# A change to a kernel

A Trainium2 kernel in Tile for eight cores. Each change is traced through the code before it is run; then its result is given, and at the end why.

## The inputs

From the reference program:

~~~python
D_MODEL = 1024
BATCH = 1
SEQ = 1024
DEPTH = 1
N_ATT_HEADS = 4
ATT_DK = 64
ATT_DV = 2 * ATT_DK
ATT_QK_W = N_ATT_HEADS * 2 * ATT_DK
ATT_V_W = N_ATT_HEADS * ATT_DV
Q_BLOCK = 128
CHUNK = 128
SGU_GROUPS = 4
SGU_GROUP_DIM = 128
SGU_W = SGU_GROUPS * SGU_GROUP_DIM
IN_W = 2 * ATT_QK_W + ATT_V_W + 2 * SGU_W
BRANCH_W = ATT_V_W + SGU_W
N_EXPERTS = 16
CAP_FACTOR = 2
D_FF_EXPERT = 2048
EPS = 1e-6
kernel_name = "hybrid_diffattn_sgu_ec_moe_encoder"
_drawn_inputs = setup_float32
def setup_float32(seed: int = 0) -> dict:
    key = jax.random.key(0)
    ks = jax.random.split(key, 24)
    f32 = jnp.float32
    L, D = DEPTH, D_MODEL
    nrm = lambda k, shape, scale: jax.random.normal(k, shape, f32) * scale
    return {
        "x": jax.random.normal(ks[0], (BATCH, SEQ, D), f32),
        "norm_mix_g": 1.0 + nrm(ks[1], (L, D), 0.02),
        "w_in": nrm(ks[2], (L, D, IN_W), D ** -0.5),
        "w_gate": nrm(ks[3], (L, D, 2 * D), D ** -0.5),
        "b_gate": nrm(ks[4], (L, 2 * D), 0.02),
        "lam_q1": nrm(ks[5], (L, ATT_DK), 0.1),
        "lam_k1": nrm(ks[6], (L, ATT_DK), 0.1),
        "lam_q2": nrm(ks[7], (L, ATT_DK), 0.1),
        "lam_k2": nrm(ks[8], (L, ATT_DK), 0.1),
        "subln_g": 1.0 + nrm(ks[9], (L, ATT_DV), 0.02),
        "sgu_ln_g": 1.0 + nrm(ks[10], (L, SGU_W), 0.02),
        "sgu_ln_b": nrm(ks[11], (L, SGU_W), 0.02),
        "sgu_w": nrm(ks[12], (L, SGU_GROUPS, CHUNK, CHUNK), CHUNK ** -0.5),
        "sgu_b": 1.0 + nrm(ks[13], (L, SGU_GROUPS, CHUNK), 0.02),
        "w_branch": nrm(ks[14], (L, BRANCH_W, D), (BRANCH_W // 2) ** -0.5),
        "w_out": nrm(ks[15], (L, D, D), D ** -0.5),
        "norm_ffn_g": 1.0 + nrm(ks[16], (L, D), 0.02),
        "w_router": nrm(ks[17], (L, D, N_EXPERTS), D ** -0.5),
        "w_e_gate": nrm(ks[18], (L, N_EXPERTS, D, D_FF_EXPERT), D ** -0.5),
        "w_e_up": nrm(ks[19], (L, N_EXPERTS, D, D_FF_EXPERT), D ** -0.5),
        "w_e_down": nrm(ks[20], (L, N_EXPERTS, D_FF_EXPERT, D), D_FF_EXPERT ** -0.5),
        "final_norm_g": 1.0 + nrm(ks[21], (D,), 0.02),
    }
def setup_float32(seed=0):
    import zlib
    import numpy as np
    out = dict(_drawn_inputs(seed))
    spreads = {}
    factors = {'b_gate': 8.0,
     'lam_q1': 8.0,
     'lam_k2': 3.091,
     'subln_g': 5.011,
     'sgu_ln_g': 6.726,
     'sgu_ln_b': 7.367,
     'sgu_b': 7.644,
     'norm_ffn_g': 4.49,
     'final_norm_g': 2.749}
    for name, (base, spread) in spreads.items():
        noise = np.random.default_rng([zlib.crc32(name.encode()), seed]).standard_normal(out[name].shape)
        drawn = base * np.exp(spread * noise) if base else spread * noise
        out[name] = __import__('jax').numpy.asarray(drawn.astype(out[name].dtype))
    for name, factor in factors.items():
        out[name] = (out[name] * factor).astype(out[name].dtype)
    return out
def setup_inputs():
    return {k: jnp.asarray(v).astype(jnp.bfloat16) for k, v in setup_float32(0).items()}
~~~

## The kernel

This version passes the check below.

~~~python
import numpy as np
import concourse.bass as bass
import concourse.tile as tile
from concourse import mybir
BF = mybir.dt.bfloat16
F16 = mybir.dt.float16
F32 = mybir.dt.float32
I32 = mybir.dt.int32
ACT = mybir.ActivationFunctionType
ALU = mybir.AluOpType
AX = mybir.AxisListType
G8 = [list(range(8))]
EPS = 1e-6
ALL = ("core_a", "core_b", "hbm")
def input_shard_spec():
    return {
        "x": (None, ALL, None),
        "w_e_gate": (None, ALL, None, None),
        "w_e_up": (None, ALL, None, None),
        "w_e_down": (None, ALL, None, None),
        "final_norm_g": (ALL,),
    }
def core_tables():
    pos = np.arange(1024, dtype=np.float32)
    r = np.arange(128, dtype=np.float32)
    aug = np.zeros((8, 3, 5, 1024), np.float16)
    bd = np.zeros((8, 128, 128), np.float16)
    for c in range(8):
        s = 2.0 ** (-2.0 * (c // 2 + 1))
        aug[c, 1, 0:2], aug[c, 2, 0:2] = -s * pos, 1.0
        aug[c, 0, 2:5] = 1.0
        aug[c, 1, 2], aug[c, 2, 2] = 1.0, s * pos
        aug[c, 1, 3], aug[c, 2, 3] = -1.0, -s * pos
        bd[c] = -s * np.abs(r[:, None] - r[None, :])
    return aug, bd
def sync_dep(tc, later, earlier):
    tc.add_manual_dep(
        later.ins, earlier.ins.name,
        mybir.DependencyInfo(mybir.DependencyClass.Sync, mybir.DependencyReason.DATA),
        reason="pace",
    )
def kernel(tc, ins, outs):
    nc = tc.nc
    out = outs[0]
    V, S, P, T = nc.vector, nc.scalar, nc.gpsimd, nc.tensor
    aug_np, bd_np = core_tables()
    augd = nc.inline_tensor(aug_np, name="augtab")
    bdd = nc.inline_tensor(bd_np, name="bdtab")
    cst = np.zeros((128, 1152 + 8), np.float16)
    cst[:, 0:128] = np.eye(128)
    cst[:, 128:1152] = np.arange(1024)[None, :]
    cst[:, 1152:1160] = np.arange(8)[None, :] * 128
    cstd = nc.inline_tensor(cst, name="csttab")
    colt = np.zeros((128, 8, 2), np.float16)
    colt[:, :, 0] = np.arange(128)[:, None]
    colt[:, :, 1] = 128 * np.arange(8)[None, :]
    coltd = nc.inline_tensor(colt, name="colttab")
    selt = np.zeros((6, 2, 128), np.float16)
    selt[0:3, 0], selt[3:6, 1] = 1.0, 1.0
    seld = nc.inline_tensor(selt, name="seltab")
    trid = nc.inline_tensor(np.triu(np.ones((128, 128), np.float16), 1), name="tritab")
    RING = 22
    ctx = []
    def pool(**kw):
        p = tc.tile_pool(**kw)
        ctx.append(p)
        return p.__enter__()
    cp = pool(name="const", bufs=1)
    wp = pool(name="wring", bufs=RING)
    sp = pool(name="scratch", bufs=1)
    ps_cm = tc.tile_pool(name="psum", bufs=1, space=bass.MemoryType.PSUM)
    psum = [ps_cm.__enter__()]
    def bank(shape, dt=F32, name="bk", tag="sm"):
        n = {"sm": 1, "av": 1, "s2": 2, "s1": 2, "big": 2}[tag]
        return psum[0].tile(shape, dt, name=name, tag=tag, bufs=n)
    rot = ["sm", "av", "s2", "s2"]
    rotc = [0]
    def sm(shape, dt=F32, name="smt", tag=None):
        if tag is None:
            tag = rot[rotc[0] % len(rot)]
            rotc[0] += 1
        return bank(shape, dt, name, tag)
    def big(shape, dt=F32, name="bigt"):
        return bank(shape, dt, name, "big")
    loads = []
    def wload(src, shape):
        t = wp.tile([128, 2048], BF, name="wchunk", tag="w")
        a, b = shape
        v = t[:].rearrange("p (a b) -> p a b", a=a)
        i = nc.sync.dma_start(out=v, in_=src)
        lag = 2 if len(loads) < 46 else 3
        if len(loads) >= lag:
            sync_dep(tc, i, loads[-lag])
        loads.append(i)
        return v
    ms = tc.manual_schedule()
    ms.__enter__()
    S.preload_act_table_set("natural_log_exp_and_others")
    xt = cp.tile([128, 1024], BF, name="xt")
    nc.sync.dma_start(out=xt[:], in_=ins["x"][0])
    cf = cp.tile([128, 256], F16, name="cf")
    S.dma_start(out=cf[:], in_=cstd[:, 0:256])
    vec = cp.tile([8, 128], BF, name="vec")
    S.dma_start(out=vec[:], in_=ins["norm_mix_g"].rearrange("o (k p) -> (o k) p", p=128))
    vecb = cp.tile([25, 128], BF, name="vecb")
    wz = cp.tile([128, 512], BF, name="wz")
    V.memset(wz[:], 0.0)
    epsc = cp.tile([128, 1], F32, name="epsc")
    V.memset(epsc[:], EPS)
    pid = nc.gpsimd.partition_id()
    id16 = cf[:, 0:128]
    iota128 = cf[:, 128:256]
    win = ins["w_in"][0]
    def colchunk(w, c0):
        return wload(w[:, c0:c0 + 256].rearrange("(k p) f -> p k f", p=128), (8, 256))
    wq = [colchunk(win, 256 * i) for i in range(4)]
    dp_cm = tc.tile_pool(name="dense", bufs=1)
    dp = dp_cm.__enter__()
    aug = dp.tile([128, 5, 1024], F16, name="aug")
    V.memset(aug[64:128, :, :], 0.0)
    vaug = dp.tile([128, 8, 132], F16, name="vaug")
    V.memset(vaug[:, :, 128:132], 1.0)
    qa1, qa2, kL, kR, kD = (aug[:, i, :] for i in range(5))
    bdiag = dp.tile([128, 128], F16, name="bdiag")
    P.dma_start(out=aug[64:67, :, :], in_=augd[bass.ds(pid, 1)].rearrange("o r v f -> (o r) v f"))
    P.dma_start(out=bdiag[:], in_=bdd[bass.ds(pid, 1)].rearrange("o p f -> (o p) f"))
    def late_loads():
        lamv = dp.tile([128, 4, 64], BF, name="lamv")
        for i, n in enumerate(["lam_q1", "lam_k1", "lam_q2", "lam_k2"]):
            nc.sync.dma_start(out=lamv[:, i, :], in_=ins[n][0, :].partition_broadcast(128))
        wr = cp.tile([128, 8, 16], BF, name="wr")
        nc.sync.dma_start(out=wr[:], in_=ins["w_router"][0].rearrange("(k p) e -> p k e", p=128))
        sel = cp.tile([6, 2, 128], F16, name="sel")
        nc.sync.dma_start(out=sel[:], in_=seld[:, :, :])
        tri = cp.tile([128, 128], F16, name="tri")
        nc.sync.dma_start(out=tri[:], in_=trid[:, :])
        colb0 = cp.tile([128, 8, 2], F16, name="colb0")
        nc.sync.dma_start(out=colb0[:], in_=coltd[:, :, :])
        return lamv, wr, sel, tri, colb0
    wus = [colchunk(win, 1536 + 256 * i) for i in range(4)]
    wq += [colchunk(win, 1024 + 256 * i) for i in range(2)]
    slg = dp.tile([128, 512], BF, name="slg")
    slb = dp.tile([128, 512], BF, name="slb")
    sbb = dp.tile([128, 512], BF, name="sbb")
    sw = dp.tile([128, 4, 128], BF, name="sw")
    nc.sync.dma_start(out=slg[:], in_=ins["sgu_ln_g"][0, :].partition_broadcast(128))
    nc.sync.dma_start(out=slb[:], in_=ins["sgu_ln_b"][0, :].partition_broadcast(128))
    nc.sync.dma_start(out=sw[:], in_=ins["sgu_w"][0].rearrange("g t s -> t g s"))
    nc.sync.dma_start(out=sbb[:], in_=ins["sgu_b"][0].rearrange("g t -> (g t)").partition_broadcast(128))
    P.dma_start(out=vecb[0:16, :], in_=ins["b_gate"].rearrange("o (k p) -> (o k) p", p=128))
    P.dma_start(out=vecb[16:24, :], in_=ins["norm_ffn_g"].rearrange("o (k p) -> (o k) p", p=128))
    P.dma_start(out=vecb[24:25, :], in_=ins["subln_g"][:, :])
    wg = [colchunk(ins["w_gate"][0], 256 * i) for i in range(8)]
    lamv, wr, sel, tri, colb0 = late_loads()
    wb = [colchunk(ins["w_branch"][0], 256 * i) for i in range(4)]
    wo = []
    for h in range(2):
        for c in range(2):
            wo.append(wload(ins["w_out"][0][512 * c:512 * c + 512, 512 * h:512 * h + 512].rearrange("(k p) f -> p k f", p=128), (4, 512)))
    iota1k = cp.tile([128, 1024], F16, name="iota1k")
    nc.sync.dma_start(out=iota1k[:], in_=cstd[:, 128:1152])
    gfb = cp.tile([128, 1024], BF, name="gfb")
    nc.sync.dma_start(out=gfb[:], in_=ins["norm_ffn_g"][0, :].partition_broadcast(128))
    glb = cp.tile([128, 128], BF, name="glb")
    nc.sync.dma_start(out=glb[:], in_=ins["final_norm_g"][:].partition_broadcast(128))
    def expert_loads(e):
        g, u, d = [], [], []
        for j in range(8):
            g.append(colchunk(ins["w_e_gate"][0, e], 256 * j))
            u.append(colchunk(ins["w_e_up"][0, e], 256 * j))
        for h in range(2):
            for j in range(4):
                d.append(wload(ins["w_e_down"][0, e][512 * j:512 * j + 512, 512 * h:512 * h + 512].rearrange("(k p) f -> p k f", p=128), (4, 512)))
        return g, u, d
    idb = cp.tile([128, 128], BF, name="idb")
    V.tensor_copy(idb[:], id16)
    idf = cp.tile([128, 128], F32, name="idf")
    V.tensor_copy(idf[:], id16)
    junk = cp.tile([128, 1024], F32, name="junk")
    ss = cp.tile([128, 1], F32, name="ss")
    S.activation(junk[:], xt[:], ACT.Square, accum_out=ss[:])
    rstd = cp.tile([128, 1], F32, name="rstd")
    def rsqrt_act(dst, src, n):
        S.activation(dst, src, ACT.Ln, bias=epsc[:], scale=1.0 / n)
        S.activation(dst, dst, ACT.Exp, scale=-0.5)
    rsqrt_act(rstd[:], ss[:], 1024.0)
    def rsqrt(dst, src, n):
        m = list(dst.shape)
        y, xh, t = (sp.tile(m, F32, name="rq%d" % i, tag="rq%d" % i, bufs=2) for i in range(3))
        V.tensor_scalar(xh[:], src, 1.0 / n, EPS, ALU.mult, ALU.add)
        V.tensor_scalar(y[:].bitcast(I32), xh[:].bitcast(I32), 1, None, ALU.arith_shift_right)
        V.tensor_scalar(y[:].bitcast(I32), y[:].bitcast(I32), -1, 0x5F3759DF, ALU.mult, ALU.add)
        V.tensor_scalar(xh[:], xh[:], -0.5, None, ALU.mult)
        for it in range(2):
            if m[1] == 1:
                V.scalar_tensor_tensor(t[:], y[:], xh[:], y[:], ALU.mult, ALU.mult)
            else:
                V.tensor_tensor(t[:], y[:], y[:], ALU.mult)
                V.tensor_tensor(t[:], t[:], xh[:], ALU.mult)
            V.scalar_tensor_tensor(dst if it == 1 else y[:], t[:], 1.5, y[:], ALU.add, ALU.mult)
    def warm(n, tag="s1"):
        wt = bank([128, 512], F32, "wt", tag)
        for _ in range(n):
            T.matmul(wt[:], wz[:, 0:128], wz[:], start=True, stop=True)
    warm(10)
    vcol = cp.tile([128, 33], F32, name="vcol")
    vps = sm([128, 8], BF, name="vps", tag="av")
    T.transpose(vps[:], vec[:], idb[0:8, 0:8])
    V.tensor_copy(vcol[:, 0:8], vps[:])
    xpt = []
    for h in range(2):
        xps = sm([128, 4, 128], BF, name="xps", tag="s2")
        for k in range(4):
            T.transpose(xps[:, k, :], xt[:, 512 * h + 128 * k:512 * h + 128 * k + 128], idb[:])
        xpt.append(xps)
    rbp = sm([128, 128], name="rbp", tag="sm")
    T.matmul(rbp[:], rstd[:].broadcast_to([128, 128]), idf[:], start=True, stop=True)
    RB = dp.tile([128, 128], F32, name="RB")
    V.tensor_copy(RB[:], rbp[:])
    hT = dp.tile([128, 8, 128], F16, name="hT")
    for k in range(8):
        V.scalar_tensor_tensor(hT[:, k, :], xpt[k // 4][:, k % 4, :], vcol[:, k:k + 1], RB[:], ALU.mult, ALU.mult)
    def projT(w2, tag=None):
        pt = sm([128, 4, 128], name="projT", tag=tag)
        for c in range(4):
            for k in range(8):
                T.matmul(pt[:, c, :], w2[c // 2][:, k, 128 * (c % 2):128 * (c % 2) + 128], hT[:, k, :], start=k == 0, stop=k == 7)
        return pt
    def projN(w2):
        pt = sm([128, 512], name="projN")
        for c in range(2):
            for k in range(8):
                T.matmul(pt[:, 256 * c:256 * c + 256], hT[:, k, :], w2[c][:, k, :], start=k == 0, stop=k == 7)
        return pt
    qs = dp.tile([64, 8, 128], F16, name="qs")
    ks = dp.tile([64, 8, 128], F16, name="ks")
    vs = dp.tile([128, 8, 128], F16, name="vs")
    pq = projT(wq[0:2])
    for c in range(2):
        S.activation(qs[:, c::2, :], pq[64 * c:64 * c + 64], ACT.Copy, scale=0.125)
    pk = projT(wq[2:4])
    for c in range(2):
        V.tensor_copy(ks[:, c::2, :], pk[64 * c:64 * c + 64])
    with tc.collective(replica_groups=G8, shared_outs=[qa1[0:64, :], kL[0:64, :]], sems=1) as cc:
        (r,) = cc.sems
        n = cc.remote_dma_broadcast_einops(qa1[0:64, :].rearrange("p (r f) -> p r f", r=8), qs[:], remote_sem=r, rearrange="R p S f -> S p R f")
        n += cc.remote_dma_broadcast_einops(kL[0:64, :].rearrange("p (r f) -> p r f", r=8), ks[:], remote_sem=r, rearrange="R p S f -> S p R f")
        cc.wait_inc(r, n, acquire=[qa1[0:64, :], kL[0:64, :]])
    pu = projT(wus[0:2])
    uT = dp.tile([128, 512], F32, name="uT")
    S.activation(uT[:], pu[:].rearrange("p c t -> p (c t)"), ACT.Gelu)
    pss = projN(wus[2:4])
    sg = dp.tile([128, 512], F32, name="sg")
    S.activation(sg[:], pss[:], ACT.Gelu)
    S.preload_act_table_set("exp_and_others")
    sguT = dp.tile([128, 4, 128], F16, name="sguT")
    def v_stage():
        pv = projN(wq[4:6])
        S.activation(vs[:, 0::2, :], pv[:].rearrange("p (h f) -> p h f", h=4), ACT.Copy)
        V.tensor_copy(vs[:, 1::2, :], vs[:, 0::2, :])
        with tc.collective(replica_groups=G8, shared_outs=[vaug[:, :, 0:128]], sems=1) as cc:
            (r,) = cc.sems
            n = cc.remote_dma_broadcast_einops(vaug[:, :, 0:128], vs[:], remote_sem=r, rearrange="R p S f -> S p R f")
            cc.wait_inc(r, n, acquire=[vaug[:, :, 0:128]])
    snt = dp.tile([128, 512], F16, name="sn")
    swT = dp.tile([128, 4, 128], BF, name="swT")
    st6 = dp.tile([128, 6], F32, name="st6")
    mv = dp.tile([128, 2], F32, name="mv")
    srs = dp.tile([128, 1], F32, name="srs")
    def sgu_a():
        V.bn_stats(st6[:], sg[:])
        V.bn_aggr(mv[:], st6[:])
        yield
        y, xh, t = (dp.tile([128, 1], F32, name="sq%d" % i) for i in range(3))
        V.tensor_scalar(xh[:], mv[:, 1:2], EPS, None, ALU.add)
        V.tensor_scalar(y[:].bitcast(I32), xh[:].bitcast(I32), 1, None, ALU.arith_shift_right)
        yield
        V.tensor_scalar(y[:].bitcast(I32), y[:].bitcast(I32), -1, 0x5F3759DF, ALU.mult, ALU.add)
        V.tensor_scalar(xh[:], xh[:], -0.5, None, ALU.mult)
        yield
        for it in range(2):
            V.scalar_tensor_tensor(t[:], y[:], xh[:], y[:], ALU.mult, ALU.mult)
            yield
            V.scalar_tensor_tensor(srs[:] if it else y[:], t[:], 1.5, y[:], ALU.add, ALU.mult)
            yield
        V.tensor_scalar(sg[:], sg[:], mv[:, 0:1], srs[:], ALU.subtract, ALU.mult)
        yield
        V.tensor_tensor(sg[:], sg[:], slg[:], ALU.mult)
        yield
        V.tensor_tensor(snt[:], sg[:], slb[:], ALU.add)
        while True:
            yield
    def sgu_b():
        swp = sm([128, 4, 128], BF, name="swp", tag="sm")
        for g in range(4):
            T.transpose(swp[:, g, :], sw[:, g, :], idb[:])
        S.activation(swT[:], swp[:], ACT.Copy)
    def sgu_c():
        zps = sm([128, 4, 128], name="zps", tag="sm")
        for g in range(4):
            T.matmul(zps[:, g, :], snt[:, 128 * g:128 * g + 128], swT[:, g, :], start=True, stop=True)
        zb = dp.tile([128, 512], F32, name="zb")
        V.tensor_tensor(zb[:], zps[:].rearrange("p g t -> p (g t)"), sbb[:], ALU.add)
        V.tensor_tensor(sguT[:].rearrange("p g t -> p (g t)"), zb[:], uT[:], ALU.mult)
    tg = dp.tile([128, 16, 128], F32, name="tg")
    def gate_pe(gi, tag="sm"):
        return gi, projT(wg[2 * gi:2 * gi + 2], tag=tag)
    def gate_act(gp):
        gi, pg = gp
        for c in range(4):
            m = 4 * gi + c
            S.activation(tg[:, m, :], pg[:, c, :], ACT.Tanh, bias=bgh[:, m:m + 1], scale=0.5)
    V.tensor_copy(qa2[0:64, :], qa1[0:64, :])
    V.tensor_copy(kD[0:64, :], kL[0:64, :])
    V.tensor_copy(kR[0:64, :], kL[0:64, :])
    oall = dp.tile([128, 8, 128], F32, name="oall")
    negm = dp.tile([128, 8], F16, name="negm")
    rden = dp.tile([128, 8], F32, name="rden")
    s1t, s2t, pTt = {}, {}, {}
    def att_a(j):
        s1 = s1t[j] = bank([128, 1024], F32, "s1", "s1")
        a, b = 128 * j, 128 * j + 128
        for c0 in (0, 512):
            lo, hi = c0, min(c0 + 512, a)
            if lo < hi:
                T.matmul(s1[:, lo:hi], qa1[:, a:b], kL[:, lo:hi], start=True, stop=True)
            lo, hi = max(c0, b), c0 + 512
            if lo < hi:
                T.matmul(s1[:, lo:hi], qa1[:, a:b], kR[:, lo:hi], start=True, stop=True)
            if c0 <= a < c0 + 512:
                T.matmul(s1[:, a:b], qa1[:, a:b], kD[:, a:b], start=True, stop=False)
                T.matmul(s1[:, a:b], id16, bdiag[:], start=False, stop=True)
        V.tensor_reduce(negm[:, j:j + 1], s1[:], axis=AX.X, op=ALU.max, negate=True)
    def att_m(j):
        s2t[j] = sm([128, 4, 128], name="s2", tag="s2")
        mr = s2t[j][64:65, 0, :]
        T.matmul(mr, negm[:, j:j + 1], id16, start=True, stop=True)
        S.activation(qa2[64:65, 128 * j:128 * j + 128], mr, ACT.Copy)
    def att_b(j):
        a, b = 128 * j, 128 * j + 128
        pT = pTt[j] = dp.tile([128, 8, 128], F16, name="pT", tag="pT", bufs=4)
        for h in range(2):
            s2 = s2t[j] if h == 0 else sm([128, 4, 128], name="s2", tag="s2")
            for kt in range(4 * h, 4 * h + 4):
                kk = slice(128 * kt, 128 * kt + 128)
                kv = kL if kt < j else (kR if kt > j else kD)
                T.matmul(s2[:, kt % 4, :], kv[:, kk], qa2[:, a:b], start=True, stop=kt != j)
                if kt == j:
                    T.matmul(s2[:, kt % 4, :], id16, bdiag[:], start=False, stop=True)
            S.activation(pT[:, 4 * h:4 * h + 4, :], s2[:], ACT.Exp)
    def att_c(j, tag="av"):
        av = sm([128, 132], name="avt", tag=tag)
        for kt in range(8):
            T.matmul(av[:, 0:129], pTt[j][:, kt, :], vaug[:, kt, 0:129], start=kt == 0, stop=kt == 7)
        V.reciprocal(rden[:, j:j + 1], av[:, 128:129])
        V.tensor_scalar(oall[:, j, :], av[:, 0:128], rden[:, j:j + 1], None, ALU.mult)
    bgh = cp.tile([128, 16], F32, name="bgh")
    subg = cp.tile([128, 1], F32, name="subg")
    def vecb_cols():
        vpb = sm([128, 26], BF, name="vpb", tag="sm")
        T.transpose(vpb[:, 0:25], vecb[:], idb[0:25, 0:25])
        V.tensor_copy(vcol[:, 8:33], vpb[:, 0:25])
        V.tensor_scalar(bgh[:], vcol[:, 8:24], 0.5, None, ALU.mult)
        V.tensor_scalar(subg[:], vcol[:, 32:33], 1.0 - 0.2, None, ALU.mult)
    nlam = dp.tile([128, 1], F32, name="nlam")
    wrf = cp.tile([128, 8, 16], F32, name="wrf")
    gq = []
    def lam_a():
        lj = dp.tile([128, 2, 64], F32, name="lj")
        V.tensor_tensor(lj[:], lamv[:, 0::2, :], lamv[:, 1::2, :], ALU.mult)
        l2 = dp.tile([128, 2], F32, name="l2")
        V.tensor_reduce(l2[:], lj[:], axis=AX.X, op=ALU.add)
        le = dp.tile([128, 2], F32, name="le")
        S.activation(le[:], l2[:], ACT.Exp)
        return le
    fill = {1: [sgu_b], 2: [vecb_cols], 3: [lambda: gq.append(gate_pe(0))], 5: [lambda: gq.append(gate_pe(1))], 7: [sgu_c]}
    LAG = 3
    sgen = sgu_a()
    att_a(0)
    next(sgen)
    att_a(1)
    next(sgen)
    for j in range(8):
        att_m(j)
        if j < 6:
            att_a(j + 2)
            next(sgen)
        att_b(j)
        if j == 0:
            v_stage()
        if gq:
            gate_act(gq.pop())
        if j >= LAG:
            att_c(j - LAG)
            next(sgen)
        for f in fill.get(j, []):
            f()
    att_c(5, "sm")
    att_c(6, "av")
    att_c(7, "sm")
    le = lam_a()
    V.scalar_tensor_tensor(nlam[:], le[:, 1:2], -0.2, le[:, 0:1], ALU.add, ALU.subtract)
    V.tensor_tensor(wrf[:], wr[:], vcol[:, 24:32].unsqueeze(2).broadcast_to([128, 8, 16]), ALU.mult)
    orecv = dp.tile([128, 8, 128], F32, name="orecv")
    with tc.collective(replica_groups=G8, shared_outs=[orecv[:]], sems=1) as cc:
        (r,) = cc.sems
        n = cc.remote_dma_broadcast_einops(orecv[:], oall[:], remote_sem=r, rearrange="R p S f -> S p R f")
        cc.wait_inc(r, n, acquire=[orecv[:]])
    g2 = gate_pe(2, "s2")
    gate_act(g2)
    g3 = gate_pe(3, "s2")
    gate_act(g3)
    msg = dp.tile([128, 8, 128], F32, name="msg")
    pysg = []
    for h in range(2):
        py = sm([128, 4, 128], name="py", tag=("sm", "av")[h])
        for c in range(4):
            w = wb[2 * h + c // 2]
            for k in range(4):
                T.matmul(py[:, c, :], w[:, 4 + k, 128 * (c % 2):128 * (c % 2) + 128], sguT[:, k, :], start=k == 0, stop=k == 3)
        pysg.append(py)
    warm(8)
    at = dp.tile([128, 4, 128], F32, name="at")
    V.scalar_tensor_tensor(at[:], orecv[:, 1::2, :], nlam[:], orecv[:, 0::2, :], ALU.mult, ALU.add)
    ass = dp.tile([128, 4], F32, name="ass")
    asj = dp.tile([128, 2, 128], F32, name="asj")
    for h in range(4):
        V.scalar_tensor_tensor(asj[:, 1, :], at[:, h, :], 1.0, at[:, h, :], ALU.mult, ALU.mult, accum_out=ass[:, h:h + 1])
    rsqrt(ass[:], ass[:], 128.0)
    at16 = dp.tile([128, 4, 128], F16, name="at16")
    V.tensor_tensor(at16[:], at[:], ass[:].unsqueeze(2).broadcast_to([128, 4, 128]), ALU.mult)
    for h in range(2):
        V.scalar_tensor_tensor(msg[:, 4 * h:4 * h + 4, :], tg[:, 8 + 4 * h:12 + 4 * h, :], 1.0, pysg[h][:], ALU.add, ALU.mult)
    atp = sm([128, 4, 128], F16, name="atp", tag="s2")
    for h in range(4):
        T.transpose(atp[:, h, :], at16[:, h, :], id16)
    attT = dp.tile([128, 4, 128], F16, name="attT")
    S.activation(attT[:], atp[:], ACT.Copy, scale=subg[:])
    mixT = dp.tile([128, 8, 128], F16, name="mixT")
    pys = []
    for h in range(2):
        py = sm([128, 4, 128], name="py", tag="s2")
        for c in range(4):
            w = wb[2 * h + c // 2]
            for k in range(4):
                T.matmul(py[:, c, :], w[:, k, 128 * (c % 2):128 * (c % 2) + 128], attT[:, k, :], start=k == 0, stop=k == 3)
        ya = dp.tile([128, 4, 128], F32, name="ya", tag="ya", bufs=2)
        V.scalar_tensor_tensor(ya[:], tg[:, 4 * h:4 * h + 4, :], 1.0, py[:], ALU.add, ALU.mult)
        V.tensor_tensor(mixT[:, 4 * h:4 * h + 4, :], ya[:], msg[:, 4 * h:4 * h + 4, :], ALU.add)
    x2 = cp.tile([128, 1024], F32, name="x2")
    ssq = dp.tile([128, 2], F32, name="ssq")
    x2T = dp.tile([128, 8, 128], F32, name="x2T")
    x2g = dp.tile([128, 1024], F32, name="x2g")
    h2b = cp.tile([128, 1024], BF, name="h2b")
    pos = [sm([128, 512], name="po", tag="s2"), sm([128, 512], name="po", tag="sm")]
    for kk in range(2):
        for h in range(2):
            for k in range(4 * kk, 4 * kk + 4):
                T.matmul(pos[h][:], mixT[:, k, :], wo[2 * h + kk][:, k % 4, :], start=k == 0, stop=k == 7)
    for h in range(2):
        hs = slice(512 * h, 512 * h + 512)
        V.scalar_tensor_tensor(x2[:, hs], pos[h][:], 0.5, xt[:, hs], ALU.mult, ALU.add)
        P.tensor_tensor(x2g[:, hs], x2[:, hs], gfb[:, hs], ALU.mult)
    lp = sm([128, 16], name="lp", tag="av")
    for h in range(2):
        hs = slice(512 * h, 512 * h + 512)
        S.activation(junk[:, hs], x2[:, hs], ACT.Square, accum_out=ssq[:, h:h + 1])
        xp = sm([128, 4, 128], name="xp", tag="s2")
        for k in range(4):
            T.transpose(xp[:, k, :], x2[:, 512 * h + 128 * k:512 * h + 128 * k + 128], idf[:])
        if h == 0:
            S.activation(x2T[:, 0:4, :], xp[:], ACT.Copy)
        else:
            V.tensor_copy(x2T[:, 4:8, :], xp[:])
    for k in range(8):
        T.matmul(lp[:], x2T[:, k, :], wrf[:, k, :], start=k == 0, stop=k == 7)
    warm(6)
    rs2 = cp.tile([128, 1], F32, name="rs2")
    V.tensor_tensor(rs2[:], ssq[:, 0:1], ssq[:, 1:2], ALU.add)
    rsqrt(rs2[:], rs2[:], 1024.0)
    nmx = dp.tile([128, 1], F32, name="nmx")
    V.tensor_reduce(nmx[:], lp[:], axis=AX.X, op=ALU.max, negate=True)
    V.tensor_tensor(nmx[:], nmx[:], rs2[:], ALU.mult)
    ex = dp.tile([128, 16], F32, name="ex")
    exs = dp.tile([128, 1], F32, name="exs")
    S.activation(ex[:], lp[:], ACT.Exp, bias=nmx[:], scale=rs2[:], accum_out=exs[:])
    rex = dp.tile([128, 1], F32, name="rex")
    V.reciprocal(rex[:], exs[:])
    aff = cp.tile([128, 16, 4], F32, name="aff")
    V.tensor_scalar(aff[:, :, 0], ex[:], rex[:], 1e-30, ALU.mult, ALU.max)
    ai = aff[:].bitcast(I32)
    V.tensor_scalar(ai[:, :, 1], ai[:, :, 0], 3, 1, ALU.bitwise_or, ALU.bitwise_xor)
    pcs = dp.tile([128, 16, 3], BF, name="pcs")
    res = dp.tile([128, 16], F32, name="res")
    V.tensor_copy(pcs[:, :, 0], aff[:, :, 1])
    V.tensor_tensor(res[:], aff[:, :, 1], pcs[:, :, 0], ALU.subtract)
    V.tensor_copy(pcs[:, :, 1], res[:])
    V.tensor_tensor(pcs[:, :, 2], res[:], pcs[:, :, 1], ALU.subtract)
    apT = sm([48, 128], BF, name="apT", tag="sm")
    T.transpose(apT[:], pcs[:].rearrange("p e f -> p (e f)"), idb[:])
    warm(4)
    affT = cp.tile([48, 128], BF, name="affT")
    V.tensor_scalar(ai[:, :, 3], ai[:, :, 1], 1, None, ALU.bitwise_or)
    V.tensor_scalar(ai[:, :, 2], ai[:, :, 1], 3, None, ALU.bitwise_xor)
    V.tensor_copy(affT[:], apT[:])
    S.activation(h2b[:], x2g[:], ACT.Copy, scale=rs2[:])
    affc = cp.tile([128, 8, 2, 4], F32, name="affc")
    affr = cp.tile([6, 8, 128], BF, name="affr")
    dp_cm.__exit__(None, None, None)
    ps_cm.__exit__(None, None, None)
    ps2_cm = tc.tile_pool(name="psum2", bufs=1, space=bass.MemoryType.PSUM, reuse_waits="tile")
    psum[0] = ps2_cm.__enter__()
    fp_cm = tc.tile_pool(name="ffn", bufs=1, reuse_waits="tile")
    fp = fp_cm.__enter__()
    h2all = fp.tile([128, 8, 1024], BF, name="h2all", tag="hx")
    x2r = fp.tile([128, 8, 128], F32, name="x2r")
    with tc.collective(replica_groups=G8, shared_outs=[affc[:], affr[:], h2all[:], x2r[:]], sems=3) as cc:
        r0, r1, r2 = cc.sems
        n0 = cc.remote_dma_broadcast_einops(affr[:], affT[:], remote_sem=r0, rearrange="R (S e) t -> S e R t")
        n0 += cc.remote_dma_broadcast_einops(affc[:], aff[:].rearrange("p (s e) f -> p s e f", s=8), remote_sem=r0, rearrange="R p S e f -> S p R e f")
        n1 = cc.remote_dma_broadcast_einops(h2all[:], h2b[:], remote_sem=r1, repeat="R p f -> S p R f")
        n2 = cc.remote_dma_broadcast_einops(x2r[:], x2[:].rearrange("p (s f) -> p s f", s=8), remote_sem=r2, rearrange="R p S f -> S p R f")
        cc.wait_inc(r0, n0, acquire=[affc[:], affr[:]])
        cc.wait_inc(r1, n1, acquire=[h2all[:]])
        cc.wait_inc(r2, n2, acquire=[x2r[:]])
    idx = cp.tile([128, 2], F32, name="idx")
    gval = cp.tile([128, 2], F32, name="gval")
    NA = 5
    st = {}
    one = fp.tile([128, 1], BF, name="one")
    V.memset(one[:], 1.0)
    def rank_pe(e):
        for bn in ("bp", "bd"):
          bp = st[e, bn] = big([128, 1024], name=bn)
          for h in range(2):
            T.matmul(bp[:, 512 * h:512 * h + 512], sel[:, e, :], affr[:].rearrange("p r t -> p (r t)")[:, 512 * h:512 * h + 512], start=True, stop=True)
    def rank_act(e):
        bp = st[e, "bp"]
        cnt = st[e, "cnt"] = fp.tile([128, 8, 2], F32, name="cnt", tag="cnt", bufs=2)
        V.memset(cnt[:], 0.0)
        cj = fp.tile([128, 1024], BF, name="cj", tag="cj")
        for j in range(NA):
            c = 128 * j
            if j:
                S.activation(cj[:, 0:c], bp[:, 0:c], ACT.Sign, bias=affc[:, j, e, 2:3], scale=-1.0, accum_out=cnt[:, j, 0:1])
            S.activation(cj[:, c:], bp[:, c:], ACT.Sign, bias=affc[:, j, e, 3:4], scale=-1.0, accum_out=cnt[:, j, 1:2])
    def rank_tie(e):
        bp = st[e, "bd"]
        eq = fp.tile([128, 8, 128], BF, name="eq", tag="eq")
        V.tensor_tensor(eq[:], bp[:].rearrange("p (j t) -> p j t", j=8), affc[:, :, e, 1].unsqueeze(2).broadcast_to([128, 8, 128]), ALU.is_equal)
        V.tensor_tensor(eq[:], eq[:], tri[:].unsqueeze(1).broadcast_to([128, 8, 128]), ALU.mult)
        st[e, "eq"] = eq
    def tie_pe(e):
        tp = sm([128, 8], name="tp")
        for j in range(8):
            T.matmul(tp[:, j:j + 1], st[e, "eq"][:, j, :], one[:], start=True, stop=True)
        st[e, "tj"] = tp
    def rank_cnt(e):
        bp, cnt, tj = st[e, "bd"], st[e, "cnt"], st[e, "tj"]
        dj = fp.tile([128, 1024], BF, name="dj", tag="dj")
        for j in range(NA, 8):
            c = 128 * j
            V.tensor_scalar(dj[:, 0:c], bp[:, 0:c], affc[:, j, e, 2:3], 0.0, ALU.is_gt, ALU.add, accum_out=cnt[:, j, 0:1])
            V.tensor_scalar(dj[:, c:], bp[:, c:], affc[:, j, e, 3:4], 0.0, ALU.is_gt, ALU.add, accum_out=cnt[:, j, 1:2])
        rk = fp.tile([128, 8], F32, name="rk", tag="rk", bufs=2)
        V.tensor_tensor(rk[:], cnt[:, :, 0], cnt[:, :, 1], ALU.add)
        V.tensor_scalar(rk[:, 0:NA], rk[:, 0:NA], -0.5, 512.0, ALU.mult, ALU.add)
        V.tensor_tensor(rk[:], rk[:], tj[:], ALU.add)
        Pm = st[e, "Pm"] = fp.tile([128, 8, 128], BF, name="Pm", tag="Pm", bufs=2)
        for j in range(8):
            V.tensor_scalar(Pm[:, j, :], iota128, rk[:, j:j + 1], None, ALU.is_equal)
    def cols(e):
        ce = st[e, "ce"] = fp.tile([128, 8, 4], BF, name="ce", tag="ce", bufs=2)
        P.tensor_copy(ce[:, :, 2:4], colb0[:])
        P.tensor_copy(ce[:, :, 0], affc[:, :, e, 0])
        alo = fp.tile([128, 8], F32, name="alo", tag="alo", bufs=2)
        P.tensor_tensor(alo[:], affc[:, :, e, 0], ce[:, :, 0], ALU.subtract)
        P.tensor_copy(ce[:, :, 1], alo[:])
    def gather(e):
        Pm, ce = st[e, "Pm"], st[e, "ce"]
        xsT = st[e, "xsT"] = fp.tile([128, 8, 128], BF, name="xsT", tag="xsT", bufs=2)
        for h in range(2):
            gp = sm([128, 4, 128], name="gp")
            for d in range(4):
                dd = 4 * h + d
                for j in range(8):
                    T.matmul(gp[:, d, :], h2all[:, j, 128 * dd:128 * dd + 128], Pm[:, j, :], start=j == 0, stop=j == 7)
            V.tensor_copy(xsT[:, 4 * h:4 * h + 4, :], gp[:])
        ip = sm([128, 4], name="ip")
        for j in range(8):
            T.matmul(ip[:], Pm[:, j, :], ce[:, j, :], start=j == 0, stop=j == 7)
        ips = fp.tile([128, 4], F32, name="ips", tag="ips", bufs=2)
        V.tensor_copy(ips[:], ip[:])
        V.tensor_tensor(gval[:, e:e + 1], ips[:, 0:1], ips[:, 1:2], ALU.add)
        V.tensor_tensor(idx[:, e:e + 1], ips[:, 2:3], ips[:, 3:4], ALU.add)
    W = {e: expert_loads(e) for e in range(2)}
    idxa = cp.tile([128, 8, 2], F32, name="idxa")
    x3s = fp.tile([128, 8, 128], BF, name="x3s")
    def gateup(e, f4):
        wge, wue, _ = W[e]
        if f4 == 0:
            st[e, "hid"] = fp.tile([128, 16, 128], BF, name="hid", tag="hid", bufs=2)
        pa = sm([128, 4, 128], name="pa")
        pb = sm([128, 4, 128], name="pb")
        for dst, w in ((pa, wge), (pb, wue)):
            for c in range(4):
                wc = w[2 * f4 + c // 2]
                for k in range(8):
                    T.matmul(dst[:, c, :], wc[:, k, 128 * (c % 2):128 * (c % 2) + 128], st[e, "xsT"][:, k, :], start=k == 0, stop=k == 7)
        sa = fp.tile([128, 4, 128], F32, name="sa", tag="sa", bufs=2)
        S.activation(sa[:], pa[:], ACT.Silu)
        V.tensor_tensor(st[e, "hid"][:, 4 * f4:4 * f4 + 4, :], sa[:], pb[:], ALU.mult)
    def down(e):
        wde = W[e][2]
        ysb = fp.tile([128, 8, 128], BF, name="ysb", tag="ysb", bufs=2)
        for h in range(2):
            pd = sm([128, 512], name="pd")
            for f in range(16):
                T.matmul(pd[:], st[e, "hid"][:, f, :], wde[4 * h + f // 4][:, f % 4, :], start=f == 0, stop=f == 15)
            S.activation(ysb[:, 4 * h:4 * h + 4, :].rearrange("p a b -> p (a b)"), pd[:], ACT.Copy, scale=gval[:, e:e + 1])
        yr = st[e, "yr"] = fp.tile([128, 8, 128], BF, name="yr", tag="yr", bufs=2)
        with tc.collective(replica_groups=G8, shared_outs=[yr[:]], sems=1) as cc:
            (r,) = cc.sems
            n = cc.remote_dma_broadcast_einops(yr[:], ysb[:], remote_sem=r, rearrange="R p S f -> S p R f")
            cc.wait_inc(r, n, acquire=[yr[:]])
    def onehot(e, rng):
        if (e, "PT") not in st:
            st[e, "PT"] = fp.tile([128, 8, 1024], BF, name="PT", tag="PT")
        for rr in rng:
            V.tensor_scalar(st[e, "PT"][:, rr, :], iota1k[:], idxa[:, rr, e:e + 1], None, ALU.is_equal)
    def combine(e):
        comb = big([128, 8, 128], name="comb")
        for i in range(8):
            for rr in range(8):
                T.matmul(comb[:, i, :], st[e, "PT"][:, rr, 128 * i:128 * i + 128], st[e, "yr"][:, rr, :], start=rr == 0, stop=rr == 7)
        V.tensor_tensor(x2r[:] if e == 0 else x3s[:], comb[:], x2r[:], ALU.add)
    cols(0)
    cols(1)
    rank_pe(0)
    rank_act(0)
    rank_tie(0)
    warm(6, "sm")
    tie_pe(0)
    warm(8, "s2")
    rank_cnt(0)
    rank_pe(1)
    rank_act(1)
    gather(0)
    rank_tie(1)
    gateup(0, 0)
    tie_pe(1)
    rank_cnt(1)
    gateup(0, 1)
    gateup(0, 2)
    gather(1)
    with tc.collective(replica_groups=G8, shared_outs=[idxa[:]], sems=1) as cc:
        (r,) = cc.sems
        n = cc.remote_dma_broadcast_einops(idxa[:], idx[:], remote_sem=r, repeat="R p f -> S p R f")
        cc.wait_inc(r, n, acquire=[idxa[:]])
    for f4 in range(3, 4):
        gateup(0, f4)
        onehot(0, range(0, 4))
        if f4 > 1:
            onehot(0, range(4 * f4 - 8, 4 * f4 - 4))
    down(0)
    gateup(1, 0)
    gateup(1, 1)
    combine(0)
    gateup(1, 2)
    onehot(1, range(0, 4))
    gateup(1, 3)
    onehot(1, range(4, 8))
    down(1)
    S.preload_act_table_set("natural_log_exp_and_others")
    x3f = fp.tile([128, 8, 128], F32, name="x3f")
    ssp = fp.tile([128, 8], F32, name="ssp")
    ssr = fp.tile([128, 4, 8, 2], F32, name="ssr")
    x3 = fp.tile([128, 4, 8, 2, 128], BF, name="x3", tag="hx")
    sqj = fp.tile([128, 128], F32, name="sqj")
    for p in range(4):
        cb = sm([128, 2, 128], name="cb")
        for i in range(2):
            for rr in range(8):
                q = 256 * p + 128 * i
                T.matmul(cb[:, i, :], st[1, "PT"][:, rr, q:q + 128], st[1, "yr"][:, rr, :], start=rr == 0, stop=rr == 7)
        pp = slice(2 * p, 2 * p + 2)
        V.tensor_tensor(x3f[:, pp, :], cb[:], x2r[:, pp, :], ALU.add)
        for i in range(2):
            S.activation(sqj[:], x3f[:, 2 * p + i, :], ACT.Square, accum_out=ssp[:, 2 * p + i:2 * p + i + 1])
        V.tensor_tensor(x3s[:, pp, :], x3f[:, pp, :], glb[:].unsqueeze(1).broadcast_to([128, 2, 128]), ALU.mult)
    with tc.collective(replica_groups=G8, shared_outs=[x3[:], ssr[:]], sems=4) as cc:
        rs = list(cc.sems)
        ns = []
        for p in range(4):
            pp = slice(2 * p, 2 * p + 2)
            n = cc.remote_dma_broadcast_einops(ssr[:, p], ssp[:, pp], remote_sem=rs[p], repeat="R p i -> S p R i")
            n += cc.remote_dma_broadcast_einops(x3[:, p], x3s[:, pp, :], remote_sem=rs[p], repeat="R p i f -> S p R i f")
            ns.append(n)
        for p in range(4):
            cc.wait_inc(rs[p], ns[p], acquire=[x3[:, p], ssr[:, p]])
    fss = fp.tile([128, 8], F32, name="fss")
    for p in range(4):
        pp = slice(2 * p, 2 * p + 2)
        V.tensor_reduce(fss[:, pp], ssr[:, p].rearrange("p r i -> p i r"), axis=AX.X, op=ALU.add)
        rsqrt_act(fss[:, pp], fss[:, pp], 1024.0)
        oi = fp.tile([128, 2, 1024], BF, name="oi", tag="oi", bufs=3)
        for i in range(2):
            V.tensor_scalar(oi[:, i, :].rearrange("p (r f) -> p r f", r=8), x3[:, p, :, i, :], fss[:, 2 * p + i:2 * p + i + 1], None, ALU.mult)
        nc.sync.dma_start(out=out[0, 256 * p:256 * p + 256, :].rearrange("(i p) d -> p i d", p=128), in_=oi[:])
    ms.__exit__(None, None, None)
    fp_cm.__exit__(None, None, None)
    ps2_cm.__exit__(None, None, None)
    for p in reversed(ctx):
        p.__exit__(None, None, None)
~~~

## The check

Each version is built for the chip and then run in the instruction-level simulator with its race detector on. The run must end, and the outputs must be finite and agree with the reference within bounds. A version can fail by a data race, a semaphore race, a deadlock, NaN or inf, wrong values, a read of memory that it has not written, or a refusal by the build. The simulator fills memory that was never written with NaN and refuses most reads of bytes that still belong to an earlier tile. Tile gives a tile its slot at its first write; tiles of one tag take their slots in the order in which the code first writes them, while other ready work may be reordered; a deadlock over slots is found when the kernel is built.

## Change 1, to the kernel above

~~~diff
--- before.py
+++ after.py
@@ -202,24 +202,18 @@
         wt = bank([128, 512], F32, "wt", tag)
         for _ in range(n):
             T.matmul(wt[:], wz[:, 0:128], wz[:], start=True, stop=True)
-    warm(10)
+    warm(7)
     vcol = cp.tile([128, 33], F32, name="vcol")
     vps = sm([128, 8], BF, name="vps", tag="av")
     T.transpose(vps[:], vec[:], idb[0:8, 0:8])
     V.tensor_copy(vcol[:, 0:8], vps[:])
-    xpt = []
+    hT = dp.tile([128, 8, 128], F16, name="hT")
     for h in range(2):
         xps = sm([128, 4, 128], BF, name="xps", tag="s2")
         for k in range(4):
             T.transpose(xps[:, k, :], xt[:, 512 * h + 128 * k:512 * h + 128 * k + 128], idb[:])
-        xpt.append(xps)
-    rbp = sm([128, 128], name="rbp", tag="sm")
-    T.matmul(rbp[:], rstd[:].broadcast_to([128, 128]), idf[:], start=True, stop=True)
+        V.tensor_tensor(hT[:, 4 * h:4 * h + 4, :], xps[:], vcol[:, 4 * h:4 * h + 4].unsqueeze(2).broadcast_to([128, 4, 128]), ALU.mult)
     RB = dp.tile([128, 128], F32, name="RB")
-    V.tensor_copy(RB[:], rbp[:])
-    hT = dp.tile([128, 8, 128], F16, name="hT")
-    for k in range(8):
-        V.scalar_tensor_tensor(hT[:, k, :], xpt[k // 4][:, k % 4, :], vcol[:, k:k + 1], RB[:], ALU.mult, ALU.mult)
     def projT(w2, tag=None):
         pt = sm([128, 4, 128], name="projT", tag=tag)
         for c in range(4):
@@ -236,11 +230,14 @@
     ks = dp.tile([64, 8, 128], F16, name="ks")
     vs = dp.tile([128, 8, 128], F16, name="vs")
     pq = projT(wq[0:2])
-    for c in range(2):
-        S.activation(qs[:, c::2, :], pq[64 * c:64 * c + 64], ACT.Copy, scale=0.125)
+    rbp = sm([128, 128], name="rbp", tag="sm")
+    T.matmul(rbp[:], rstd[:].broadcast_to([128, 128]), idf[:], start=True, stop=True)
+    S.activation(RB[:], rbp[:], ACT.Copy)
     pk = projT(wq[2:4])
-    for c in range(2):
-        V.tensor_copy(ks[:, c::2, :], pk[64 * c:64 * c + 64])
+    for dst, pt, sc in ((qs, pq, 0.125), (ks, pk, 1.0)):
+        for c in range(2):
+            rb = RB[64 * c:64 * c + 64, :].unsqueeze(1).broadcast_to([64, 4, 128])
+            V.scalar_tensor_tensor(dst[:, c::2, :], pt[64 * c:64 * c + 64], sc, rb, ALU.mult, ALU.mult)
     with tc.collective(replica_groups=G8, shared_outs=[qa1[0:64, :], kL[0:64, :]], sems=1) as cc:
         (r,) = cc.sems
         n = cc.remote_dma_broadcast_einops(qa1[0:64, :].rearrange("p (r f) -> p r f", r=8), qs[:], remote_sem=r, rearrange="R p S f -> S p R f")
@@ -248,15 +245,17 @@
         cc.wait_inc(r, n, acquire=[qa1[0:64, :], kL[0:64, :]])
     pu = projT(wus[0:2])
     uT = dp.tile([128, 512], F32, name="uT")
-    S.activation(uT[:], pu[:].rearrange("p c t -> p (c t)"), ACT.Gelu)
+    uz = dp.tile([128, 4, 128], F32, name="uz")
+    V.tensor_tensor(uz[:], pu[:], RB[:].unsqueeze(1).broadcast_to([128, 4, 128]), ALU.mult)
+    S.activation(uT[:], uz[:].rearrange("p c t -> p (c t)"), ACT.Gelu)
     pss = projN(wus[2:4])
     sg = dp.tile([128, 512], F32, name="sg")
-    S.activation(sg[:], pss[:], ACT.Gelu)
+    S.activation(sg[:], pss[:], ACT.Gelu, scale=rstd[:])
     S.preload_act_table_set("exp_and_others")
     sguT = dp.tile([128, 4, 128], F16, name="sguT")
     def v_stage():
         pv = projN(wq[4:6])
-        S.activation(vs[:, 0::2, :], pv[:].rearrange("p (h f) -> p h f", h=4), ACT.Copy)
+        S.activation(vs[:, 0::2, :], pv[:].rearrange("p (h f) -> p h f", h=4), ACT.Copy, scale=rstd[:])
         V.tensor_copy(vs[:, 1::2, :], vs[:, 0::2, :])
         with tc.collective(replica_groups=G8, shared_outs=[vaug[:, :, 0:128]], sems=1) as cc:
             (r,) = cc.sems
@@ -304,12 +303,15 @@
         V.tensor_tensor(sguT[:].rearrange("p g t -> p (g t)"), zb[:], uT[:], ALU.mult)
     tg = dp.tile([128, 16, 128], F32, name="tg")
     def gate_pe(gi, tag="sm"):
-        return gi, projT(wg[2 * gi:2 * gi + 2], tag=tag)
-    def gate_act(gp):
-        gi, pg = gp
-        for c in range(4):
+        pg = projT(wg[2 * gi:2 * gi + 2], tag=tag)
+        gz = dp.tile([128, 4, 128], F32, name="gz", tag="gz", bufs=2)
+        V.tensor_tensor(gz[:], pg[:], RB[:].unsqueeze(1).broadcast_to([128, 4, 128]), ALU.mult)
+        return gi, gz
+    def gate_act(gp, cs=range(4)):
+        gi, gz = gp
+        for c in cs:
             m = 4 * gi + c
-            S.activation(tg[:, m, :], pg[:, c, :], ACT.Tanh, bias=bgh[:, m:m + 1], scale=0.5)
+            S.activation(tg[:, m, :], gz[:, c, :], ACT.Tanh, bias=bgh[:, m:m + 1], scale=0.5)
     V.tensor_copy(qa2[0:64, :], qa1[0:64, :])
     V.tensor_copy(kD[0:64, :], kL[0:64, :])
     V.tensor_copy(kR[0:64, :], kL[0:64, :])
@@ -373,13 +375,17 @@
         le = dp.tile([128, 2], F32, name="le")
         S.activation(le[:], l2[:], ACT.Exp)
         return le
-    fill = {1: [sgu_b], 2: [vecb_cols], 3: [lambda: gq.append(gate_pe(0))], 5: [lambda: gq.append(gate_pe(1))], 7: [sgu_c]}
+    def gate_fill(gi):
+        g = gate_pe(gi)
+        gq.extend([(g, (0, 1)), (g, (2, 3))])
+    fill = {1: [sgu_b], 2: [vecb_cols], 3: [lambda: gate_fill(0)], 5: [lambda: gate_fill(1)], 6: [sgu_c]}
     LAG = 3
     sgen = sgu_a()
     att_a(0)
     next(sgen)
     att_a(1)
     next(sgen)
+    cq = {3: [0], 4: [1, 2], 5: [3], 6: [4], 7: [5, 6, 7]}
     for j in range(8):
         att_m(j)
         if j < 6:
@@ -389,15 +395,12 @@
         if j == 0:
             v_stage()
         if gq:
-            gate_act(gq.pop())
-        if j >= LAG:
-            att_c(j - LAG)
+            gate_act(*gq.pop(0))
+        for c in cq.get(j, []):
+            att_c(c, "sm" if c == 6 else "av")
             next(sgen)
         for f in fill.get(j, []):
             f()
-    att_c(5, "sm")
-    att_c(6, "av")
-    att_c(7, "sm")
     le = lam_a()
     V.scalar_tensor_tensor(nlam[:], le[:, 1:2], -0.2, le[:, 0:1], ALU.add, ALU.subtract)
     V.tensor_tensor(wrf[:], wr[:], vcol[:, 24:32].unsqueeze(2).broadcast_to([128, 8, 16]), ALU.mult)
@@ -410,6 +413,7 @@
     gate_act(g2)
     g3 = gate_pe(3, "s2")
     gate_act(g3)
+    S.preload_act_table_set("natural_log_exp_and_others")
     msg = dp.tile([128, 8, 128], F32, name="msg")
     pysg = []
     for h in range(2):
@@ -426,7 +430,7 @@
     asj = dp.tile([128, 2, 128], F32, name="asj")
     for h in range(4):
         V.scalar_tensor_tensor(asj[:, 1, :], at[:, h, :], 1.0, at[:, h, :], ALU.mult, ALU.mult, accum_out=ass[:, h:h + 1])
-    rsqrt(ass[:], ass[:], 128.0)
+    rsqrt_act(ass[:], ass[:], 128.0)
     at16 = dp.tile([128, 4, 128], F16, name="at16")
     V.tensor_tensor(at16[:], at[:], ass[:].unsqueeze(2).broadcast_to([128, 4, 128]), ALU.mult)
     for h in range(2):
@@ -567,8 +571,9 @@
         V.tensor_scalar(rk[:, 0:NA], rk[:, 0:NA], -0.5, 512.0, ALU.mult, ALU.add)
         V.tensor_tensor(rk[:], rk[:], tj[:], ALU.add)
         Pm = st[e, "Pm"] = fp.tile([128, 8, 128], BF, name="Pm", tag="Pm", bufs=2)
-        for j in range(8):
-            V.tensor_scalar(Pm[:, j, :], iota128, rk[:, j:j + 1], None, ALU.is_equal)
+        rk16 = fp.tile([128, 8], F16, name="rk16", tag="rk16", bufs=2)
+        V.tensor_copy(rk16[:], rk[:])
+        V.tensor_tensor(Pm[:], iota128.unsqueeze(1).broadcast_to([128, 8, 128]), rk16[:].unsqueeze(2).broadcast_to([128, 8, 128]), ALU.is_equal)
     def cols(e):
         ce = st[e, "ce"] = fp.tile([128, 8, 4], BF, name="ce", tag="ce", bufs=2)
         P.tensor_copy(ce[:, :, 2:4], colb0[:])
~~~

### Trace

1. Hunks in order.
   - `warm(10)` becomes `warm(7)` (tag s1).
   - `hT` is written by two `V.tensor_tensor` operations from `xps` and `vcol`, without the RMS factor. The early `rbp`/`RB` block is removed.
   - After `pq`, a new `rbp` (PSUM, tag `"sm"`) is filled and `RB` is written by ScalarE. The `qs`/`ks` writes move behind `pk` and multiply by `RB`.
   - New `uz` (2048 bytes) feeds the `uT` Gelu. `sg` and `vs` take `scale=rstd[:]`.
   - `gate_pe` writes `gz` (2 bufs of 2048 bytes) times `RB`, and `gate_act` takes a list of `c`.
   - `fill` changes, `sgu_c` moves to j=6, and `att_c` calls follow `cq`.
   - The `natural_log_exp_and_others` set is preloaded after `g3`, and `rsqrt_act` replaces `rsqrt` on `ass`.
   - `Pm` comes from one broadcast compare with `rk16` in F16.

2. `hT` block. `xps` is [128,4,128] BF in one PSUM bank. `vcol[:, 4h:4h+4].unsqueeze(2).broadcast_to([128,4,128])` is SBUF F32, so the instruction has one PSUM input, which VectorE allows. For h=0 it writes `hT[:, 0:4]` and for h=1 `hT[:, 4:8]`. `V.tensor_copy(vcol[:, 0:8], vps[:])` comes earlier, so all the columns it reads are written. The factor 1/rms is now missing from `hT`, so every consumer must supply it: pq and pk, pu, pss, pv and the four gates. Each is seen in the diff: `RB` for the transposed projections, `scale=rstd[:]` for the natural ones. The algebra agrees, since the token is the free index of `projT` and the partition of `projN`.

3. The moved `rbp`. Which PSUM slot does each of `pq`, `rbp` and `pk` use?
   - `bank` gives `n = {"sm": 1, "av": 1, "s2": 2, "s1": 2, "big": 2}[tag]` slots.
   - `sm` with `tag=None` takes `rot[rotc[0] % len(rot)]`, with `rot = ["sm", "av", "s2", "s2"]`.
   - Before `pq`, the calls are `vps` (tag av), `xps` (tag s2, twice) and `warm` (which uses `bank` directly). None passes `tag=None`, so `rotc[0]` is still 0.
   - `pq = projT(wq[0:2])` passes `tag=None` into `sm`, so it gets `rot[0]` = `"sm"`, and `rotc` becomes 1.
   - `rbp = sm([128, 128], name="rbp", tag="sm")` is explicit: `"sm"` as well, without touching `rotc`.
   - `pk` gets `rot[1]` = `"av"`.

   So `pq` and `rbp` share a tag with one slot. `pq` is first written by its first projection matmul and takes the slot. `rbp` is first written by `T.matmul(rbp[:], rstd[:].broadcast_to(...), idf[:], ...)` and needs `pq` released.

4. When is `pq` released? A release depends on all accessors of the tile. In the old code they were the matmuls and two `S.activation(qs[:, c::2, :], pq[...])`, none of which needed `rbp`. In the new code the readers of `pq` are `V.scalar_tensor_tensor(dst[:, c::2, :], pt[64 * c:64 * c + 64], sc, rb, ...)` with `(qs, pq, 0.125)`, for c=0 and c=1. Their operand `rb` is `RB[64 * c:64 * c + 64, :]`, written only by `S.activation(RB[:], rbp[:], ACT.Copy)`, which reads `rbp`.

   The chain is then: the `rbp` matmul waits for release of `pq`; that release waits for the two `qs` operations; they wait for the `RB` copy; the copy waits for the `rbp` matmul. This is a closed cycle.

5. Could any order break it? Tiles of one tag are first written in code order, so `rbp` cannot take the slot before `pq`; `projT(wq[0:2])` stands above the `rbp` line. No other write of `RB` remains, since `V.tensor_copy(RB[:], rbp[:])` was deleted and `RB` is now only declared above. The two tiles also cannot coexist: `bufs=n` is 1 for this tag, though the two shapes are 2048 and 512 bytes per partition. The cycle stands on every schedule.

6. Would the build refuse something earlier?
   - The new `scalar_tensor_tensor` reads `pt[64:128]` as [64,4,128] from PSUM with one SBUF operand starting at partition 64, and writes `qs[0:64, c::2, :]` as [64,4,128]; shapes agree and there is one PSUM input.
   - `uz` and `gz` have the same form: one PSUM input, SBUF F32 output.
   - `scale=rstd[:]` is a [128,1] F32 SBUF operand on ScalarE, which the Trainium skill's page "ScalarE: Activation LUTs" allows as a per-partition pointer.
   - `Pm` compares F16 with F16 from SBUF. Ranks are integers at most 1023, exact in F16.

   Nothing there is illegal.

7. Space. Const tiles come to about 24352 bytes, `wring` to 22·4096 = 90112 and scratch to 192. The dense pool was about 84512 and grows by 2048 + 4096 to about 90656. The total is about 205312 bytes, against about 208 KiB = 212992 in the Trainium skill's page "SBUF — State Buffer". About 7.5 KiB remains, so space is not the failure.

8. Attention loop. `cq` covers 0, 1, 2, 3, 4, 5, 6, 7 once each. `pT` has 4 slots: `att_b(4)` needs `pT` 0, read at j=3; `att_b(6)` needs `pT` 2, read at j=4; `att_b(7)` needs `pT` 3, read at j=5. No cycle there. `sgu_c` at j=6 needs `snt`, written by the tenth `next(sgen)`. By the end of j=5 there are 2 + 6 calls plus 1, 2 and 1 from `cq`, so 12, which suffices. Gate pops: the pairs pushed at j=3 are used at j=4 and j=5, those pushed at j=5 at j=6 and j=7. `bgh` is written at j=2, ahead of its first use.

9. Tail changes. `rsqrt_act(ass[:], ass[:], 128.0)` runs Ln with `epsc` and then Exp in place, the same function as `rsqrt`. The preloaded set holds both Exp and Ln. No fault is found here.

10. Weighing. The arithmetic, operands and space of the change hold on paper. The slot cycle on `"sm"` between `pq` and `rbp` is certain on every schedule and lies near the start. Tile should find it while placing slots, before any simulation. The forecast is a deadlock found at the build.

Verdict before the run: it deadlocks (chance of passing: 3 in 100).

### Result

The version deadlocked.

~~~text
concourse.bass_interp.DeadlockException: Deadlock detected!
Tile rbp_286 (needed by I-287, InstMatmult from kernel.py::234) is waiting for a slot of tag 'sm' of pool 'psum' (bufs=1); all of that tag's slots are held by projT_253.
Tile wchunk_204 (needed by I-205, InstDMACopy from kernel.py::90) is waiting for a slot of tag 'w' of pool 'wring' (bufs=22); all of that tag's slots are held by wchunk_126, wchunk_128, wchunk_140, wchunk_142, wchunk_144, wchunk_146, wchunk_148, wchunk_150, wchunk_163, wchunk_165, wchunk_167, wchunk_169, wchunk_171, wchunk_173, wchunk_175, wchunk_177, wchunk_192, wchunk_194, wchunk_196, wchunk_198, wchunk_200, wchunk_202.
If the tiles on a line above must be live at the same time, raise bufs= for their tag or give some of them another tag.
Core 0, ins I-207, InstDMACopy from kernel.py::90 deadlocked waiting for instruction I-205, InstDMACopy from kernel.py::90 to start in instruction I-207
Core 0, ins I-209, InstDMACopy from kernel.py::161 deadlocked waiting for instruction I-207, InstDMACopy from kernel.py::90 to start in instruction I-209
Core 0, ins I-211, InstDMACopy from kernel.py::163 deadlocked waiting for instruction I-209, InstDMACopy from kernel.py::161 to start in instruction I-211
Core 0, ins I-213, InstDMACopy from kernel.py::165 deadlocked waiting for instruction I-211, InstDMACopy from kernel.py::163 to start in instruction I-213
Core 0, ins I-288, InstActivation from kernel.py::235 deadlocked waiting for instruction I-287, InstMatmult from kernel.py::234 to complete in instruction I-288
Core 0, ins I-290, InstMatmult from kernel.py::221 deadlocked waiting for instruction I-287, InstMatmult from kernel.py::234 to start in instruction I-290
Core 0, ins I-291, InstMatmult from kernel.py::221 deadlocked waiting for instruction I-290, InstMatmult from kernel.py::221 to start in instruction I-291
[cut]
~~~

## Trying a fix

Steps 3 to 5 found this fault: rbp_286 is the new `rbp`, I-287 its matmul, projT_253 is `pq`, and I-288 is the copy into `RB`, all around the single slot of tag 'sm'. The wchunk_204 line is likely a follower, since the change leaves loads and ring alone. With these readers of `pq`, a repair must let `rbp` be written while `pq` is unread; 's2' has two slots, whose `xps` tiles the `hT` products free.

~~~diff
--- before.py
+++ after.py
@@ -231,5 +231,5 @@
     vs = dp.tile([128, 8, 128], F16, name="vs")
     pq = projT(wq[0:2])
-    rbp = sm([128, 128], name="rbp", tag="sm")
+    rbp = sm([128, 128], name="rbp", tag="s2")
     T.matmul(rbp[:], rstd[:].broadcast_to([128, 128]), idf[:], start=True, stop=True)
     S.activation(RB[:], rbp[:], ACT.Copy)
~~~

On 's2' the order becomes `xps`, `xps`, `rbp`, `pu`, `pss`. `rbp` needs only an `hT` product, and its own release needs only the ScalarE copy, so the cycle opens. An explicit tag leaves `rotc` alone, and PSUM stays at eight banks. Later users of 'sm' and 'av' are read before the next first write. The feed-forward pool comes to about 91488 bytes, for a total near 206144, which fits. The risk left is numerical or a second fault hidden by the build's stop. Chance of passing: 84 in 100.

The patched version passed the check.

The pass confirms that `rbp` on 's2' opens the cycle and that no second fault that the check can find stood behind it; nothing was run on a chip. The patch cures the fault and gives up no line of the change; `pss` may reuse the `rbp` slot after the `RB` copy. Moving the `rbp` block above `pq` would also open it, with `pq` then waiting for the copy. "`rbp` needs only an `hT` product" is false: its matmul also reads `rstd` and `idf`.

## Why change 1 failed

The deciding rule, that a tile waits while all of its tag's slots are held by earlier tiles not yet released, comes from Tile and the message; the single slot of "sm" comes from `bank`. In the passing kernel `rbp` stood above `pq` on "sm": `RB` was copied from it before the first write of `pq`, and `hT`, which the matmuls of `pq` read, was made with `RB`. The release of `pq` thus depended on `rbp`, but `rbp` waited for nothing of `pq`, so there was no cycle.

On a chip. The build stops while the instructions are being ordered, so no program exists and nothing reaches a chip.

The trace in hindsight. The forecast was right. Steps 3 to 5 decided it. One clause of step 4 is false: that none of the old accessors of `pq` needed `rbp`. The old matmuls read `hT`, which was computed with `RB`, the copy of `rbp`. The cycle in the new code does not rest on that clause.

The count in step 8 holds as well: `sgu_a` writes `snt` after nine yields, in the tenth `next`, and twelve calls are made by the end of j=5.

The later slot checks of step 8 are not settled by this stop; the patched version's pass supports them.

To carry over. When a PSUM tile's readers are made to depend on a second PSUM tile, resolve both tags, including the rotated default, and check that the second is not waiting for a slot that the first holds.
